# A change to a kernel

A Trainium2 kernel in Tile. Each change is traced through the code before it is run; then its result is given, and at the end why.

## The inputs

From the reference program:

~~~python
D_MODEL = 1024
BATCH = 1
SEQ = 256
DEPTH = 2
HEAD_DIM = 64
NSA_HEADS = 6
NSA_KV_GROUPS = 2
NSA_REP = NSA_HEADS // NSA_KV_GROUPS
N_BRANCH = 3
CMP_LEN = 32
CMP_STRIDE = 16
CMP_HIDDEN = 2 * HEAD_DIM
SEL_BLOCK = 64
SEL_TOP_N = 16
WINDOW = 512
NSA_Q_BLOCK = 32
MLA_HEADS = 5
MLA_Q_RANK = 256
MLA_KV_RANK = 128
MLA_NOPE_DIM = 64
MLA_ROPE_DIM = 32
MLA_V_DIM = 64
ATTN_Q_BLOCK = 128
RET_HEADS = 5
RET_CHUNK = 128
ROPE_THETA = 500000.0
PARTIAL_ROPE_DIM = HEAD_DIM // 4
RET_THETA = 10000.0
D_FF = 4 * D_MODEL
NORM_EPS = 1e-6
NEG_INF = -1e30
FORCE_SCORE = 1e9
NSA_Q_W = NSA_HEADS * HEAD_DIM
NSA_KV_W = NSA_KV_GROUPS * HEAD_DIM
NSA_GATE_W = NSA_HEADS * N_BRANCH
MLA_OUT_W = MLA_HEADS * MLA_V_DIM
RET_W = RET_HEADS * HEAD_DIM
MIX_WIDTH = NSA_Q_W + MLA_OUT_W + RET_W
IN_SIZES = (NSA_Q_W, NSA_KV_W, NSA_KV_W, NSA_KV_W, NSA_KV_W, NSA_KV_W, NSA_KV_W, NSA_GATE_W,
            MLA_Q_RANK, MLA_KV_RANK, MLA_ROPE_DIM, RET_W, RET_W, RET_W, RET_W)
def setup_inputs(seed: int = 0) -> dict:
    key = jax.random.key(seed)
    ks = jax.random.split(key, 24)
    def nrm(k, shape, scale):
        return scale * jax.random.normal(k, shape, F32)
    def gain(k, shape):
        return 1.0 + 0.02 * jax.random.normal(k, shape, F32)
    offs = jax.random.randint(ks[1], (BATCH, 1), 0, 4096)
    positions = (jnp.arange(SEQ, dtype=jnp.int32)[None, :] + offs).astype(jnp.int32)
    return {
        'x': nrm(ks[0], (BATCH, SEQ, D_MODEL), 1.0),
        'positions': positions,
        'ln1_gain': gain(ks[2], (DEPTH, D_MODEL)),
        'w_in': nrm(ks[3], (DEPTH, D_MODEL, N_IN), D_MODEL ** -0.5),
        'cmp_pos_k': nrm(ks[4], (DEPTH, CMP_LEN, HEAD_DIM), 0.1),
        'cmp_w1_k': nrm(ks[5], (DEPTH, CMP_LEN * HEAD_DIM, CMP_HIDDEN), (CMP_LEN * HEAD_DIM) ** -0.5),
        'cmp_w2_k': nrm(ks[6], (DEPTH, CMP_HIDDEN, HEAD_DIM), CMP_HIDDEN ** -0.5),
        'cmp_pos_v': nrm(ks[7], (DEPTH, CMP_LEN, HEAD_DIM), 0.1),
        'cmp_w1_v': nrm(ks[8], (DEPTH, CMP_LEN * HEAD_DIM, CMP_HIDDEN), (CMP_LEN * HEAD_DIM) ** -0.5),
        'cmp_w2_v': nrm(ks[9], (DEPTH, CMP_HIDDEN, HEAD_DIM), CMP_HIDDEN ** -0.5),
        'mla_q_norm': gain(ks[10], (DEPTH, MLA_Q_RANK)),
        'mla_w_uq': nrm(ks[11], (DEPTH, MLA_Q_RANK, MLA_HEADS * (MLA_NOPE_DIM + MLA_ROPE_DIM)), MLA_Q_RANK ** -0.5),
        'mla_kv_norm': gain(ks[12], (DEPTH, MLA_KV_RANK)),
        'mla_w_ukv': nrm(ks[13], (DEPTH, MLA_KV_RANK, MLA_HEADS * (MLA_NOPE_DIM + MLA_V_DIM)), MLA_KV_RANK ** -0.5),
        'ret_gn_gain': gain(ks[14], (DEPTH, RET_HEADS, HEAD_DIM)),
        'w_out': nrm(ks[15], (DEPTH, MIX_WIDTH, D_MODEL), MIX_WIDTH ** -0.5),
        'ln2_gain': gain(ks[16], (DEPTH, D_MODEL)),
        'w_up': nrm(ks[17], (DEPTH, D_MODEL, D_FF), D_MODEL ** -0.5),
        'w_down': nrm(ks[18], (DEPTH, D_FF, D_MODEL), D_FF ** -0.5),
        'final_gain': gain(ks[19], (D_MODEL,)),
    }
def setup_inputs(seed=0):
    import zlib
    import numpy as np
    out = dict(_drawn_inputs(seed))
    spreads = {}
    factors = {'ln1_gain': 2.82,
     'cmp_pos_k': 8.0,
     'mla_q_norm': 8.0,
     'mla_kv_norm': 8.0,
     'ret_gn_gain': 6.718,
     'final_gain': 8.054,
     'cmp_pos_v': 6.319,
     'ln2_gain': 5.424}
    for name, (base, spread) in spreads.items():
        noise = np.random.default_rng([zlib.crc32(name.encode()), seed]).standard_normal(out[name].shape)
        drawn = base * np.exp(spread * noise) if base else spread * noise
        out[name] = __import__('jax').numpy.asarray(drawn.astype(out[name].dtype))
    for name, factor in factors.items():
        out[name] = (out[name] * factor).astype(out[name].dtype)
    return out
~~~

## The kernel

This version passes the check below. Parts that the changes do not touch are left out, as marked.

~~~python
from contextlib import ExitStack
import concourse.bass as bass
import concourse.tile as tile
from concourse import mybir
from concourse._compat import with_exitstack
F32 = mybir.dt.float32
F32R = mybir.dt.float32r
I32 = mybir.dt.int32
AF = mybir.ActivationFunctionType
ALU = mybir.AluOpType
AX = mybir.AxisListType
P = 128
D = 1024
S = 256
DEPTH = 2
DFF = 4096
EPS = 1e-6
BIG = 3e38
O_Q, O_KC, O_VS, O_A, O_R = 0, 384, 768, 1152, 1586
W_A = 434
C_ID, C_INV, N_C0 = 0, 128, 176
C_TRI, C_CM, C_VALID, C_BLK, C_DEC, N_C1 = 0, 384, 416, 417, 801, 801 + 5 * 256
MAGIC = 12582912.0
PI_LO = 3.1415925
def _parts():
    import math
    from decimal import Decimal, getcontext
    getcontext().prec = 40
    two_pi = 2.0 * math.pi
    pi = Decimal("3.14159265358979323846264338327950288419716939937510")
    def cut(v, lsbs):
        out = []
        for lsb in lsbs:
            k = int(v / Decimal(lsb))
            out.append(float(Decimal(k) * Decimal(lsb)))
            v -= Decimal(k) * Decimal(lsb)
        out.append(float(v))
        return out
    big = cut(2 * pi * 2048, [4.0, 2.0 ** -10])
    small = cut(2 * pi, [2.0 ** -9, 2.0 ** -21])
    return big, small, two_pi
# ... lines 42 to 68 left out
):
    nc = tc.nc
    const = ctx.enter_context(tc.tile_pool(name="const", bufs=1))
    p1 = ctx.enter_context(tc.tile_pool(name="p1", bufs=1))
    p2 = ctx.enter_context(tc.tile_pool(name="p2", bufs=2))
    rawp = ctx.enter_context(tc.tile_pool(name="rawp", bufs=4))
    splitp = ctx.enter_context(tc.tile_pool(name="splitp", bufs=5))
    accp = ctx.enter_context(tc.tile_pool(name="accp", bufs=4, space=bass.MemoryType.PSUM))
    wkp = ctx.enter_context(tc.tile_pool(name="wkp", bufs=4, space=bass.MemoryType.PSUM))
    def acc(name):
        return accp.tile([P, 512], F32, name=name, tag="acc")
    def wk(name):
        return wkp.tile([P, 512], F32, name=name, tag="wk")
    def scr(name, shape, dtype=F32):
        return p2.tile(shape, dtype, name=name, tag="s", bufs=7)
    def prob(name, shape, dtype=F32):
        return p2.tile(shape, dtype, name=name, tag="pr", bufs=6)
    def probT(name, shape, dtype=F32):
        return p2.tile(shape, dtype, name=name, tag="pT", bufs=4)
    def split(hi, lo, src):
        nc.scalar.copy(out=hi, in_=src)
        nc.vector.tensor_sub(lo, src, hi.bitcast(F32))
    def mm3(o, a, b, start, stop):
        nc.tensor.matmul(o, a[1], b[0], start=start, stop=False)
        nc.tensor.matmul(o, a[0], b[1], start=False, stop=False)
        nc.tensor.matmul(o, a[0], b[0], start=False, stop=stop)
    def bcast_row(t, row, n):
        nc.sync.dma_start(t, row.unsqueeze(0).broadcast_to([P, n]))
    xs = const.tile([P, 2, D], F32, name="xs")
    c0s = const.tile([P, N_C0], F32, name="c0s")
    c1s = const.tile([P, N_C1], F32, name="c1s")
    pos_i = const.tile([P, 2], I32, name="pos_i")
    xv = x.rearrange("o (t p) d -> p (o t) d", p=P)
    gains = {}
    def load_gain(key, row):
        g = p2.tile([P, D], F32, name=f"gain_{key}", tag="gain", bufs=1)
        bcast_row(g, row, D)
        gains[key] = g
    nc.sync.dma_start(xs[:, 0, :], xv[:, 0, :])
    load_gain("a0", ln1_gain[0])
    nc.sync.dma_start(c0s, c0)
    nc.sync.dma_start(xs[:, 1, :], xv[:, 1, :])
    nc.sync.dma_start(pos_i, positions.rearrange("o (t p) -> p (o t)", p=P))
# ... lines 112 to 116 left out
    mhalf = const.tile([P, 16], F32, name="mhalf")
    nc.gpsimd.memset(mhalf, -0.5)
    def rsqrt(o, ms):
        n = o.shape[-1]
        nc.gpsimd.tensor_tensor(o, ms, mhalf[:, 0:n], op=ALU.pow)
    tab_c = const.tile([P, 2, 112], F32, name="tab_c")
    tab_s = const.tile([P, 2, 112], F32, name="tab_s")
    def rope_tables():
        big, small, two_pi = _parts()
        nf = 48
        pos_f = p1.tile([P, 2], F32, name="pos_f", tag="pos_f")
        nc.vector.tensor_copy(pos_f, pos_i)
        rt = p1.tile([P, 7, 2, nf], F32, name="rt", tag="mid")
        ang, k1, k2, r, u, s1, s2 = (rt[:, i] for i in range(7))
        for t in range(2):
            nc.vector.tensor_scalar(ang[:, t], c0s[:, C_INV:C_INV + nf], pos_f[:, t:t + 1], None, op0=ALU.mult)
        def rounded(o, src, period):
            nc.vector.tensor_scalar(o, src, 1.0 / period, MAGIC, op0=ALU.mult, op1=ALU.add)
            nc.vector.tensor_scalar(o, o, MAGIC, None, op0=ALU.subtract)
        def less(o, k, part, src):
            nc.vector.scalar_tensor_tensor(o, in0=k, scalar=-part, in1=src, op0=ALU.mult, op1=ALU.add)
        rounded(k1, ang, two_pi * 2048.0)
        less(r, k1, big[0], ang)
        less(r, k1, big[1], r)
        rounded(k2, r, two_pi)
        less(r, k2, small[0], r)
        less(r, k2, small[1], r)
        nc.vector.tensor_scalar(u, k2, -small[2], None, op0=ALU.mult)
        less(u, k1, big[2], u)
        nc.vector.tensor_tensor(r, r, u, op=ALU.add)
        nc.vector.tensor_scalar(r, r, PI_LO, -PI_LO, op0=ALU.min, op1=ALU.max)
        nc.scalar.activation(s1, r, AF.Sin)
        nc.scalar.activation(s2, r, AF.Sin, scale=0.5)
        nc.vector.tensor_tensor(u, s2, s2, op=ALU.mult)
        nc.vector.tensor_scalar(u, u, -2.0, 1.0, op0=ALU.mult, op1=ALU.add)
        for off, sl, n in ((0, slice(0, 16, 2), 8), (16, slice(0, 16), 16), (48, slice(16, 48), 32)):
            for half in range(2):
                dst = slice(off + half * n, off + (half + 1) * n)
                nc.vector.tensor_copy(tab_c[:, :, dst], u[:, :, sl])
                nc.vector.tensor_scalar(tab_s[:, :, dst], s1[:, :, sl], 1.0 if half else -1.0, None, op0=ALU.mult)
    def rope(eng, X, t, off, n, dst, shape):
# ... lines 158 to 160 left out
        if m * 2 * n > 160:
            A, B = scr("ropeA", [P, m * 2 * n]), scr("ropeB", [P, m * 2 * n])
        else:
            A, B = (p2.tile([P, m * 2 * n], F32, name="rope" + z, tag="rs", bufs=4) for z in "AB")
# ... lines 165 to 172 left out
        full, hf = [P, *shape, 2 * n], [P, *shape, n]
# ... lines 174 to 180 left out
    def prep(name, loads, n):
        raw = rawp.tile([P, 2048], F32, name=f"raw_{name}", tag="raw")
        for view, src in loads:
            nc.sync.dma_start(view(raw), src)
        hs, los = [], []
        h = n // 2
        for a in range(2):
            hi = splitp.tile([P, 1024], F32R, name=f"hi{a}_{name}", tag="hi")
            lo = splitp.tile([P, 1024], F32R, name=f"lo{a}_{name}", tag="lo")
            split(hi[:, 0:h], lo[:, 0:h], raw[:, a * h:(a + 1) * h])
            hs.append(hi)
            los.append(lo)
        def part(a, b):
            i = a // h
            return hs[i][:, a - i * h:b - i * h], los[i][:, a - i * h:b - i * h]
        return part
    xT = [p1.tile([P, 8, S], F32R, name=f"xT{i}", tag=f"xT{i}") for i in range(2)]
    def norm_half(t, h, gain, ss):
        sl = slice(h * 512, (h + 1) * 512)
        xg = scr("xg", [P, 512])
        nc.vector.tensor_tensor(xg, xs[:, t, sl], gain[:, sl], op=ALU.mult)
        junk = scr("junk", [P, 512])
        nc.scalar.activation(junk, xs[:, t, sl], AF.Square, scale=1.0 / 32.0, accum_out=ss[:, t, h:h + 1])
        ps = wk("ps_xT")
        for j in range(4):
            nc.tensor.transpose(ps[:, j * P:(j + 1) * P], xg[:, j * P:(j + 1) * P], ident)
        dst = (slice(None), slice(4 * h, 4 * h + 4), slice(t * P, (t + 1) * P))
        split(xT[0][dst], xT[1][dst], ps.rearrange("p (k c) -> p k c", k=4))
    def mean_sq(ms, ss, t):
        nc.vector.scalar_tensor_tensor(ms[:, t:t + 1], in0=ss[:, t, 0:1], scalar=EPS, in1=ss[:, t, 1:2],
                                       op0=ALU.add, op1=ALU.add)
    def split_mix(mixT, k0, k1, t, src, parts=slice(None)):
        dst = (parts, slice(k0, k1), slice(t * P, (t + 1) * P))
        split(mixT[0][dst], mixT[1][dst], src)
    for l in range(DEPTH):
        L = f"l{l}_"
        ss1 = p2.tile([P, 2, 2], F32, name=L + "ss1", tag="ss1")
        ms1 = p2.tile([P, 2], F32, name=L + "ms1", tag="ms1")
        rstd = p2.tile([P, 2], F32, name=L + "rstd", tag="rstd")
# ... lines 220 to 227 left out
        mixT = [p1.tile([P, 8, S], F32R, name=f"{L}mixT{i}", tag=f"mixT{i}") for i in range(2)]
        def inproj(name, col, n, evac):
            ps = [acc(f"{L}{name}{t}") for t in range(2)]
            wv = w_in[l].rearrange("(k p) n -> p k n", p=P)
            for hf in range(2):
                w = prep(f"{L}{name}{hf}", [(
                    lambda r: r[:, 0:4 * n].rearrange("p (k n) -> p k n", k=4),
                    wv[:, 4 * hf:4 * hf + 4, col:col + n])], 4 * n)
                for t in range(2):
                    for k in range(4):
                        kt = 4 * hf + k
                        tk = slice(t * P, (t + 1) * P)
                        mm3(ps[t][:, 0:n], (xT[0][:, kt, tk], xT[1][:, kt, tk]),
                            w(k * n, (k + 1) * n),
                            start=kt == 0, stop=kt == 7)
            for t in range(2):
                evac(t, ps[t][:, 0:n])
        def scaled(o, i, t):
            nc.scalar.activation(o, i, AF.Copy, scale=rstd[:, t:t + 1])
        a_sb = [None, None]
        gate1 = [None, None]
        def evac_a(t, ps):
            a_sb[t] = scr(f"{L}a{t}", [P, W_A])
            scaled(a_sb[t], ps, t)
        inproj("A", O_A, W_A, evac_a)
        if l == 0:
            rope_tables()
        nrm = p2.tile([P, 4], F32, name=L + "nrm", tag="nrm")
        nc.sync.dma_start(nrm[:, 0:2], mla_q_norm[l].rearrange("(k p) -> p k", p=P))
        nc.sync.dma_start(nrm[:, 2:3], mla_kv_norm[l].rearrange("(k p) -> p k", p=P))
        ukv = mla_w_ukv[l].rearrange("p (h z d) -> p z h d", h=5, z=2)
        mraw = rawp.tile([P, 3, 640], F32, name=L + "mraw", tag="raw")
        nc.sync.dma_start(mraw[:, 0:2, 0:480], mla_w_uq[l].rearrange("(k p) n -> p k n", p=P))
        for z in range(2):
            nc.sync.dma_start(mraw[:, 2, z * 320:(z + 1) * 320].rearrange("p (h d) -> p h d", h=5), ukv[:, z])
        uq, uk = ([splitp.tile([P, 1024], F32R, name=f"{L}{nm}{z}", tag=z) for z in ("hi", "lo")]
                  for nm in ("uq", "uk"))
        for k, n, dst in ((0, 480, [z[:, 0:480] for z in uq]), (1, 480, [z[:, 480:960] for z in uq]),
                          (2, 640, [z[:, 0:640] for z in uk])):
            nc.scalar.activation(dst[0], mraw[:, k, 0:n], AF.Copy, scale=nrm[:, k:k + 1])
            nc.vector.scalar_tensor_tensor(dst[1], in0=mraw[:, k, 0:n], scalar=nrm[:, k:k + 1],
                                           in1=dst[0].bitcast(F32), op0=ALU.mult, op1=ALU.subtract)
        if l == 0:
            nc.sync.dma_start(c1s, c1)
        qkT = p1.tile([96, 10, S], F32, name=L + "qkT", tag="big")
        vm = []
        for t in range(2):
            a = a_sb[t]
            gate1[t] = p1.tile([P, 18], F32, name=f"{L}gate{t}", tag=f"gate{t}")
# ... lines 277 to 279 left out
            ssm = p2.tile([P, 2], F32, name="ssm", tag="ssm")
            rsm = p2.tile([P, 2], F32, name="rsm", tag="rsm")
# ... lines 282 to 302 left out
            v = p1.tile([P, 5, 64], F32, name=f"{L}vm{t}", tag=f"vm{t}")
# ... lines 304 to 309 left out
            A, B = rope(nc.gpsimd, a[:, 402:434].unsqueeze(1), t, 16, 16, None, (1,))
# ... lines 311 to 321 left out
        for t in range(2):
# ... lines 323 to 325 left out
            mm_ = p2.tile([P, 5], F32, name="mla_m", tag="mla_m")
            ls = p2.tile([P, 5], F32, name="mla_l", tag="mla_l")
# ... lines 328 to 364 left out
        w1s = [rawp.tile([P, 16, P], F32, name=f"{L}w1s{z}", tag="raw") for z in range(2)]
        w2s = p1.tile([P, 2, 64], F32, name=L + "w2s", tag="w2s")
        pos_t = p1.tile([P, 2, 2, 64], F32, name=L + "pos_t", tag="pos_t")
        kT = p1.tile([P, 528], F32, name=L + "kT", tag="kT")
        T = p1.tile([P, 2, 2, S], F32, name=L + "T", tag="mid")
        for z, (pe, w1, w2) in enumerate(((cmp_pos_k, cmp_w1_k, cmp_w2_k), (cmp_pos_v, cmp_w1_v, cmp_w2_v))):
            for b in range(2):
                nc.sync.dma_start(w1s[z][b * 64:(b + 1) * 64],
                                  w1[l, b * 1024:(b + 1) * 1024].rearrange("(a d) h -> d a h", d=64))
            nc.sync.dma_start(w2s[:, z], w2[l])
            for rep in range(8):
                nc.sync.dma_start(pos_t[rep * 16:(rep + 1) * 16, z], pe[l].rearrange("(b a) d -> a b d", b=2))
        nc.gpsimd.memset(T[64:128, :, :, S - 16:S], 0.0)
        def evac_b2(t, ps):
            kc = scr(f"{L}kc{t}", [P, 3, 2, 64])
            scaled(kc.rearrange("p a g d -> p (a g d)"), ps, t)
            X = kc[:, 0:3:2, :, 0:16]
            rope(nc.gpsimd, X, t, 0, 8, X, (2, 2))
            kp = scr("kp", [P, 2, 2, 2, 64])
            for z in range(2):
                nc.gpsimd.tensor_tensor(kp[:, z], kc[:, z].unsqueeze(2).broadcast_to([P, 2, 2, 64]),
                                        pos_t[:, z].unsqueeze(1).broadcast_to([P, 2, 2, 64]), op=ALU.add)
            ps2 = wk("ps_T")
            for j in range(4):
                nc.tensor.transpose(ps2[:, j * P:(j + 1) * P],
                                    kp.rearrange("p z g b d -> p (z g) (b d)")[:, j], ident)
            pv = ps2.rearrange("p (z g c) -> p z g c", z=2, g=2)
            nc.scalar.copy(out=T[0:64, :, :, t * P:(t + 1) * P], in_=pv[0:64])
            if t == 0:
                nc.scalar.copy(out=T[64:128, :, :, 0:112], in_=pv[64:128, :, :, 16:P])
            else:
                nc.scalar.copy(out=T[64:128, :, :, 112:240], in_=pv[64:128])
            ps3 = wk("ps_ksT")
            nc.tensor.transpose(ps3[:, 0:P], kc[:, 2].rearrange("p g d -> p (g d)"), ident)
            o = P if t == 0 else 0
            nc.vector.tensor_copy(kT[:, o:o + P], ps3[:, 0:P])
        inproj("B2", O_KC, 384, evac_b2)
        psh = wk("ps_h")
        for z in range(2):
            Tz = T[:, z].rearrange("p g c -> p (g c)")
            for a in range(16):
                nc.tensor.matmul(psh[0:32, z * P:(z + 1) * P], Tz[:, a:512:16], w1s[z][:, a, :],
                                 start=a == 0, stop=a == 15)
        hs_ = p2.tile([32, 256], F32, name="h_sb", tag="h_sb", bufs=1)
# ... lines 409 to 412 left out
        hT = p2.tile([P, 64], F32, name="hT", tag="hT", bufs=1)
        g1 = p2.tile([P, 64], F32, name="g1", tag="g1", bufs=1)
        g2 = p2.tile([P, 64], F32, name="g2", tag="g2", bufs=1)
# ... lines 416 to 420 left out
        nc.scalar.activation(g2, g1, AF.Exp, scale=-2.0 * 0.7978845608028654)
# ... lines 422 to 424 left out
        gv = p2.tile([P, 2, 3, 16], F32, name="gv", tag="gv", bufs=1)
# ... lines 426 to 433 left out
        vcb = p2.tile([96, 3, 2, 64], F32, name="vcb", tag="vcb", bufs=1)
# ... lines 435 to 437 left out
        qT = p1.tile([P, 3, S], F32, name=L + "qT", tag="qT")
        kv_sb = [None, None]
        def evac_b1(t, ps):
            q = scr("q_sb", [P, 3, 2, 64])
            scaled(q.rearrange("p r g d -> p g r d"), ps.rearrange("p (g r d) -> p g r d", g=2, r=3), t)
            qv = q.rearrange("p r g d -> p (r g) d")
            rope(nc.gpsimd, qv[:, :, 0:16], t, 0, 8, qv[:, :, 0:16], (6,))
            ps2 = wk("ps_qT")
            for r in range(3):
                nc.tensor.transpose(ps2[:, r * P:(r + 1) * P], q[:, r].rearrange("p g d -> p (g d)"), ident)
            nc.vector.tensor_copy(qT[:, :, t * P:(t + 1) * P], ps2[:, 0:384].rearrange("p (r c) -> p r c", r=3))
        def evac_b3(t, ps):
            kv = p1.tile([P, 3, P], F32, name=f"{L}kv{t}", tag=f"kv{t}")
            kv_sb[t] = kv
            scaled(kv.rearrange("p a d -> p (a d)"), ps, t)
            X = kv[:, 1].rearrange("p (g d) -> p g d", g=2)[:, :, 0:16]
            rope(nc.gpsimd, X, t, 0, 8, X, (2,))
            ps2 = wk("ps_kwT")
            nc.tensor.transpose(ps2[:, 0:P], kv[:, 1], ident)
            o = 272 + t * P
            nc.vector.tensor_copy(kT[:, o:o + P], ps2[:, 0:P])
        inproj("B1", O_Q, 384, evac_b1)
        inproj("B3", O_VS, 384, evac_b3)
        for t in range(2):
            oT = acc(f"{L}oT{t}")
            Pc = p2.tile([P, 2, 3, 16], F32, name="Pc", tag="Pc")
            nk = (t + 1) * P
            oc, ow = nk, nk + 16
            for g in range(2):
                gp = slice(g * 64, (g + 1) * 64)
                ms = p2.tile([P, 3, 3], F32, name="nsa_m", tag="nsa_m")
                ls = p2.tile([P, 3, 3], F32, name="nsa_l", tag="nsa_l")
# ... lines 470 to 519 left out
            pcT = p2.tile([96, P], F32, name="pcT", tag="pcT")
# ... lines 521 to 525 left out
        gng = p1.tile([P, 320], F32, name=L + "gng", tag="gng")
        bcast_row(gng, ret_gn_gain[l].rearrange("h d -> (h d)"), 320)
        rq, rk, rv, gs = [None] * 2, [None] * 2, [None] * 2, [None] * 2
        rT = p1.tile([P, 6, S], F32, name=L + "rT", tag="mid")
        def evac_rope(lst, nm, eng):
            def f(t, ps):
                z = scr(f"{L}{nm}{t}", [P, 5, 64])
                scaled(z.rearrange("p h d -> p (h d)"), ps, t)
                rope(eng, z, t, 48, 32, z, (5,))
                lst[t] = z.rearrange("p h d -> p (h d)")
            return f
        def evac_v(t, ps):
            rv[t] = p1.tile([P, 352], F32, name=f"{L}rv{t}", tag=f"rv{t}")
            nc.gpsimd.memset(rv[t][:, 320:352], 0.0)
            scaled(rv[t][:, 0:320], ps, t)
        def evac_g(t, ps):
            e = scr("r_e", [P, 320])
            s = p1.tile([P, 320], F32, name=f"{L}gs{t}", tag=f"gs{t}")
            scaled(s, ps, t)
            nc.gpsimd.tensor_scalar(e, s, -80.0, None, op0=ALU.max)
            nc.scalar.activation(e, e, AF.Exp, scale=-1.0)
            nc.gpsimd.tensor_scalar(e, e, 1.0, None, op0=ALU.add)
            nc.vector.reciprocal(e, e)
            nc.gpsimd.tensor_tensor(s, s, gng, op=ALU.mult)
            nc.gpsimd.tensor_tensor(s, s, e, op=ALU.mult)
            gs[t] = s
        inproj("rq", O_R, 320, evac_rope(rq, "rq", nc.vector))
        inproj("rk", O_R + 320, 320, evac_rope(rk, "rk", nc.vector))
        inproj("rg", O_R + 960, 320, evac_g)
        inproj("rv", O_R + 640, 320, evac_v)
# ... lines 556 to 565 left out
        sT = p1.tile([P, 5, 384], F32, name=L + "sT", tag="big")
# ... lines 567 to 574 left out
        for t in range(2):
# ... lines 576 to 584 left out
            mu = p2.tile([P, 5], F32, name="mu", tag="mu")
            var = p2.tile([P, 5], F32, name="var", tag="var")
# ... lines 587 to 606 left out
        load_gain(f"b{l}", ln2_gain[l])
        ss2 = p2.tile([P, 2, 2], F32, name=L + "ss2", tag="ss2")
        ms2 = p2.tile([P, 2], F32, name=L + "ms2", tag="ms2")
        rs2 = p2.tile([P, 2], F32, name=L + "rs2", tag="rs2")
        wo = w_out[l]
        won = wo[0:384].rearrange("(g r d) n -> g d r n", g=2, r=3)
        def v3(r_, ps_=slice(None), a=0, b=2):
            return r_.rearrange("p (k n) -> p k n", k=2)[ps_, a:b]
        units = [
            ((3, 4), [(lambda r_: v3(r_), wo[384:640].rearrange("(k p) n -> p k n", p=P))]),
            ((0, 1), [(lambda r_: v3(r_, slice(0, 64)), won[0][:, 0:2]),
                      (lambda r_: v3(r_, slice(64, 128)), won[1][:, 0:2])]),
            ((2, 5), [(lambda r_: v3(r_, slice(0, 64), 0, 1), won[0][:, 2:3]),
                      (lambda r_: v3(r_, slice(64, 128), 0, 1), won[1][:, 2:3]),
                      (lambda r_: v3(r_, slice(None), 1, 2), wo[640:768].unsqueeze(1))]),
            ((6, 7), [(lambda r_: v3(r_), wo[768:1024].rearrange("(k p) n -> p k n", p=P))]),
        ]
        po = [[acc(f"{L}po{t}{h}") for h in range(2)] for t in range(2)]
        ws = [prep(f"{L}wo{i}", ld, 2048) for i, (_, ld) in enumerate(units)]
        def outproj(us, t):
            for h in range(2):
                for u in us:
                    for j, kt in enumerate(units[u][0]):
                        tk = slice(t * P, (t + 1) * P)
                        sl = (j * 1024 + h * 512, j * 1024 + (h + 1) * 512)
                        mm3(po[t][h], [m[:, kt, tk] for m in mixT], ws[u](*sl),
                            start=u == 0 and j == 0, stop=u == 3 and j == 1)
        for t in range(2):
            outproj((0,), t)
        for t in range(2):
            outproj((1,), t)
        for t in range(2):
            outproj((2, 3), t)
# ... lines 640 to 646 left out
        if l + 1 < DEPTH:
            load_gain(f"a{l + 1}", ln1_gain[l + 1])
        else:
            load_gain("f", final_gain)
        pd = [[acc(f"{L}pd{t}{h}") for h in range(2)] for t in range(2)]
        wuv = w_up[l].rearrange("(k p) n -> p k n", p=P)
        wdv = w_down[l].rearrange("(k p) n -> p k n", p=P)
        NU = DFF // 256
        def up(c):
            w = prep(f"{L}wu{c}", [(lambda r_: r_.rearrange("p (k n) -> p k n", k=8),
                                    wuv[:, :, c * 256:(c + 1) * 256])], 2048)
            ps = wk("ps_up")
            for k in range(8):
                for j in range(2):
                    mm3(ps[:, j * S:(j + 1) * S], w(k * 256 + j * P, k * 256 + (j + 1) * P),
                        (xT[0][:, k, :], xT[1][:, k, :]), start=k == 0 and j == 0, stop=k == 7 and j == 1)
            r = prob("u_r", [P, 512])
            u = prob("u_u", [P, 512])
            uh = probT("u_h", [P, 512], F32R)
            ul = probT("u_l", [P, 512], F32R)
            nc.scalar.activation(r, ps, AF.Relu)
            nc.scalar.activation(uh, r, AF.Square)
            nc.vector.tensor_tensor(u, r, r, op=ALU.mult)
            nc.vector.tensor_sub(ul, u, uh.bitcast(F32))
            return uh, ul
        def down(c, us):
            w = prep(f"{L}wd{c}", [(lambda r_: v3(r_), wdv[:, 2 * c:2 * c + 2])], 2048)
            for t in range(2):
                for h in range(2):
                    for j in range(2):
                        sl = (j * 1024 + h * 512, j * 1024 + (h + 1) * 512)
                        mm3(pd[t][h], [z[:, j * S + t * P:j * S + (t + 1) * P] for z in us], w(*sl),
                            start=c == 0 and j == 0, stop=c == NU - 1 and j == 1)
        us = up(0)
# ... lines 681 to 684 left out
        ss_next = p2.tile([P, 2, 2], F32, name=L + "ssn", tag="ss1")
# ... lines 686 to 697 left out
    msf = p2.tile([P, 2], F32, name="msf", tag="ms1")
    rsf = p2.tile([P, 2], F32, name="rsf", tag="rstd")
# ... lines 700 to 708 left out
_INS = ['x', 'positions', 'ln1_gain', 'w_in', 'cmp_pos_k', 'cmp_w1_k', 'cmp_w2_k', 'cmp_pos_v', 'cmp_w1_v',
        'cmp_w2_v', 'mla_q_norm', 'mla_w_uq', 'mla_kv_norm', 'mla_w_ukv', 'ret_gn_gain', 'w_out', 'ln2_gain',
        'w_up', 'w_down', 'final_gain']
_OUTS = [((1, 256, 1024), 'float32')]
# ... lines 713 to 721 left out
    c1 = np.zeros((P, N_C1), np.float32)
# ... lines 723 to 736 left out
    key = np.arange(P)[:, None]
# ... lines 738 to 742 left out
def kernel(**inputs):
# ... lines 744 to 752 left out
    for name, a in named.items():
        arrays[name] = a
        args.append(nc.dram_tensor(name, a.shape, _mybir.dt.from_np(a.dtype), kind="ExternalInput").ap())
    for i, (shape, dtype) in enumerate(_OUTS):
        dt = _mybir.dt.from_np(_np.dtype(dtype))
        args.append(nc.dram_tensor(f"out_{i}_dram", shape, dt, kind="ExternalOutput").ap())
# ... lines 759 to 763 left out
~~~

## The check

Each version is built for the chip and then run in the instruction-level simulator with its race detector on. The run must end, and the outputs must be finite and agree with the reference within bounds. A version can fail by a data race, a semaphore race, a deadlock, NaN or inf, wrong values, a read of memory that it has not written, or a refusal by the build. The simulator fills memory that was never written with NaN and refuses most reads of bytes that still belong to an earlier tile. Tile gives a tile its slot at its first write; tiles of one tag take their slots in the order in which the code first writes them, while other ready work may be reordered; a deadlock over slots is found when the kernel is built.

## Change 1, to the kernel above

~~~diff
--- before.py
+++ after.py
@@ -20,6 +20,7 @@
 W_A = 434
 C_ID, C_INV, N_C0 = 0, 128, 176
 C_TRI, C_CM, C_VALID, C_BLK, C_DEC, N_C1 = 0, 384, 416, 417, 801, 801 + 5 * 256
+RAW, SPL, LOAD_AHEAD, SPLIT_AHEAD = 6, 6, 12, 4
 MAGIC = 12582912.0
 PI_LO = 3.1415925
 def _parts():
@@ -71,8 +72,8 @@
     const = ctx.enter_context(tc.tile_pool(name="const", bufs=1))
     p1 = ctx.enter_context(tc.tile_pool(name="p1", bufs=1))
     p2 = ctx.enter_context(tc.tile_pool(name="p2", bufs=2))
-    rawp = ctx.enter_context(tc.tile_pool(name="rawp", bufs=4))
-    splitp = ctx.enter_context(tc.tile_pool(name="splitp", bufs=5))
+    rawp = ctx.enter_context(tc.tile_pool(name="rawp", bufs=RAW))
+    splitp = ctx.enter_context(tc.tile_pool(name="splitp", bufs=SPL))
     accp = ctx.enter_context(tc.tile_pool(name="accp", bufs=4, space=bass.MemoryType.PSUM))
     wkp = ctx.enter_context(tc.tile_pool(name="wkp", bufs=4, space=bass.MemoryType.PSUM))
     def acc(name):
@@ -104,11 +105,21 @@
         g = p2.tile([P, D], F32, name=f"gain_{key}", tag="gain", bufs=1)
         bcast_row(g, row, D)
         gains[key] = g
-    nc.sync.dma_start(xs[:, 0, :], xv[:, 0, :])
-    load_gain("a0", ln1_gain[0])
+    g0 = p2.tile([1, D], F32, name="g0", tag="gain", bufs=1)
+    ones = const.tile([1, P], F32, name="ones")
+    nc.vector.memset(ones, 1.0)
+    nc.sync.dma_start(g0, ln1_gain[0:1, :])
+    nc.sync.dma_start(xs[:, 0, 0:512], xv[:, 0, 0:512])
     nc.sync.dma_start(c0s, c0)
-    nc.sync.dma_start(xs[:, 1, :], xv[:, 1, :])
-    nc.sync.dma_start(pos_i, positions.rearrange("o (t p) -> p (o t)", p=P))
+    nc.sync.dma_start(xs[:, 0, 512:D], xv[:, 0, 512:D])
+    def late_start():
+        nc.sync.dma_start(xs[:, 1, :], xv[:, 1, :])
+    def later_start():
+        nc.sync.dma_start(pos_i, positions.rearrange("o (t p) -> p (o t)", p=P))
+    gp0 = [acc(f"gp{h}") for h in range(2)]
+    for h in range(2):
+        nc.tensor.matmul(gp0[h], ones, g0[:, h * 512:(h + 1) * 512], start=True, stop=True)
+    gains["a0"] = gp0
     ident = c0s[:, C_ID:C_ID + P]
     tri = c1s[:, C_TRI:C_TRI + 384]
     valid = c1s[:, C_VALID:C_VALID + 1]
@@ -178,27 +189,179 @@
         if dst is not None:
             eng.tensor_tensor(dst, Av, Bv, op=ALU.add)
         return A, B
-    def prep(name, loads, n):
-        raw = rawp.tile([P, 2048], F32, name=f"raw_{name}", tag="raw")
-        for view, src in loads:
-            nc.sync.dma_start(view(raw), src)
-        hs, los = [], []
-        h = n // 2
-        for a in range(2):
-            hi = splitp.tile([P, 1024], F32R, name=f"hi{a}_{name}", tag="hi")
-            lo = splitp.tile([P, 1024], F32R, name=f"lo{a}_{name}", tag="lo")
-            split(hi[:, 0:h], lo[:, 0:h], raw[:, a * h:(a + 1) * h])
-            hs.append(hi)
-            los.append(lo)
-        def part(a, b):
-            i = a // h
-            return hs[i][:, a - i * h:b - i * h], los[i][:, a - i * h:b - i * h]
-        return part
+    class Stream:
+        def __init__(self):
+            self.units, self.index, self.loaded, self.done = [], {}, 0, 0
+        def add(self, key, load, split_=None):
+            self.index[key] = len(self.units)
+            self.units.append([load, split_, None, None])
+        def get(self, key):
+            i = self.index[key]
+            n = len(self.units)
+            while self.loaded < min(n, i + LOAD_AHEAD + 1):
+                u = self.units[self.loaded]
+                u[2] = u[0]()
+                self.loaded += 1
+                self.split_to(min(i + SPLIT_AHEAD + 1, self.loaded))
+            self.split_to(min(i + SPLIT_AHEAD + 1, self.loaded))
+            u = self.units[i]
+            return u[3] if u[1] else u[2]
+        def split_to(self, n):
+            while self.done < n:
+                u = self.units[self.done]
+                if u[1]:
+                    u[3] = u[1](u[2])
+                self.done += 1
+    W = Stream()
+    def raw_tile(name):
+        return rawp.tile([P, 1024], F32, name="raw_" + name, tag="raw")
+    def hilo(name):
+        return [splitp.tile([P, 1024], F32R, name=f"{z}_{name}", tag=z) for z in ("hi", "lo")]
+    def add_unit(key, pieces, n):
+        name = "_".join(str(z) for z in key)
+        def load():
+            raw = raw_tile(name)
+            for view, src in pieces:
+                nc.sync.dma_start(view(raw), src)
+            return raw
+        def split_(raw):
+            p = hilo(name)
+            split(p[0][:, 0:n], p[1][:, 0:n], raw[:, 0:n])
+            return p
+        W.add(key, load, split_)
+    def rows(ap, k):
+        return ap.rearrange("(k p) n -> p k n", p=P)[:, k]
+    KSETS = {320: ((0, 1, 2), (3, 4, 5), (6, 7)), 384: ((0, 1), (2, 3), (4, 5), (6, 7))}
+    KSETS[W_A] = KSETS[384]
+    CHUNKS = {"A": (O_A, W_A), "B2": (O_KC, 384), "B1": (O_Q, 384), "B3": (O_VS, 384), "rq": (O_R, 320),
+              "rk": (O_R + 320, 320), "rv": (O_R + 640, 320), "rg": (O_R + 960, 320)}
+    KORDER = (3, 4, 0, 1, 2, 5, 6, 7)
+    NU = DFF // 256
+    side = {}
+    def add_chunk(l, name, end=None, first=0):
+        col, n = CHUNKS[name]
+        wv = w_in[l].rearrange("(k p) n -> p k n", p=P)
+        for i, ks in list(enumerate(KSETS[n]))[first:end]:
+            m = len(ks)
+            add_unit((l, name, i), [(lambda r_, m=m, n=n: r_[:, 0:m * n].rearrange("p (k n) -> p k n", k=m),
+                                     wv[:, ks[0]:ks[-1] + 1, col:col + n])], m * n)
+    def add_side(l, name, f):
+        def load():
+            side[l, name] = f()
+        W.add((l, name), load)
+    def add_mla(l):
+        def small():
+            nrm = p2.tile([P, 4], F32, name=f"l{l}_nrm", tag="nrm")
+            nc.sync.dma_start(nrm[:, 0:2], mla_q_norm[l].rearrange("(k p) -> p k", p=P))
+            nc.sync.dma_start(nrm[:, 2:3], mla_kv_norm[l].rearrange("(k p) -> p k", p=P))
+            return nrm
+        add_side(l, "nrm", small)
+        def load_uq():
+            raw = raw_tile(f"uq{l}")
+            nc.sync.dma_start(raw[:, 0:960].rearrange("p (k n) -> p k n", k=2),
+                              mla_w_uq[l].rearrange("(k p) n -> p k n", p=P))
+            return raw
+        def load_uk():
+            raw = raw_tile(f"uk{l}")
+            ukv = mla_w_ukv[l].rearrange("p (h z d) -> p z h d", h=5, z=2)
+            for z in range(2):
+                nc.sync.dma_start(raw[:, z * 320:(z + 1) * 320].rearrange("p (h d) -> p h d", h=5), ukv[:, z])
+            return raw
+        def split_gain(name, parts):
+            def f(raw):
+                p = hilo(name)
+                nrm = side[l, "nrm"]
+                for k, a, b in parts:
+                    g = nrm[:, k:k + 1]
+                    nc.scalar.activation(p[0][:, a:b], raw[:, a:b], AF.Copy, scale=g)
+                    nc.vector.scalar_tensor_tensor(p[1][:, a:b], in0=raw[:, a:b], scalar=g,
+                                                   in1=p[0][:, a:b].bitcast(F32), op0=ALU.mult, op1=ALU.subtract)
+                return p
+            return f
+        W.add((l, "uq"), load_uq, split_gain(f"uq{l}", ((0, 0, 480), (1, 480, 960))))
+        W.add((l, "uk"), load_uk, split_gain(f"uk{l}", ((2, 0, 640),)))
+    def add_cmp(l):
+        def small():
+            w2s = p1.tile([P, 2, 64], F32, name=f"l{l}_w2s", tag="w2s")
+            pos_t = p1.tile([P, 2, 2, 64], F32, name=f"l{l}_pos_t", tag="pos_t")
+            for z, (pe, w2) in enumerate(((cmp_pos_k, cmp_w2_k), (cmp_pos_v, cmp_w2_v))):
+                nc.sync.dma_start(w2s[:, z], w2[l])
+                for rep in range(8):
+                    nc.sync.dma_start(pos_t[rep * 16:(rep + 1) * 16, z], pe[l].rearrange("(b a) d -> a b d", b=2))
+            return w2s, pos_t
+        add_side(l, "cmp", small)
+    def add_w1(l):
+        for z, w1 in enumerate((cmp_w1_k, cmp_w1_v)):
+            for i in range(2):
+                def load(z=z, w1=w1, i=i):
+                    raw = raw_tile(f"w1_{l}{z}{i}")
+                    for b in range(2):
+                        nc.sync.dma_start(
+                            raw[b * 64:(b + 1) * 64].rearrange("p (a h) -> p a h", a=8),
+                            w1[l, b * 1024 + i * 512:b * 1024 + (i + 1) * 512].rearrange("(a d) h -> d a h", d=64))
+                    return raw
+                W.add((l, "w1", z, i), load)
+    def add_out(l):
+        wo = w_out[l]
+        for kt in KORDER:
+            if kt < 3:
+                pieces = [(lambda r_, g=g: r_[g * 64:(g + 1) * 64], wo[g * 192 + kt * 64:g * 192 + (kt + 1) * 64])
+                          for g in range(2)]
+            else:
+                pieces = [(lambda r_: r_, wo[kt * P:(kt + 1) * P])]
+            add_unit((l, "wo", kt), pieces, 1024)
+    def add_up(l, c):
+        wuv = w_up[l].rearrange("(k p) n -> p k n", p=P)
+        for i in range(2):
+            add_unit((l, "wu", c, i), [(lambda r_: r_.rearrange("p (k n) -> p k n", k=4),
+                                        wuv[:, 4 * i:4 * i + 4, c * 256:(c + 1) * 256])], 1024)
+    def add_down(l, c):
+        for j in range(2):
+            add_unit((l, "wd", c, j), [(lambda r_: r_, w_down[l][(2 * c + j) * P:(2 * c + j + 1) * P])], 1024)
+    def gain_unit(l, key, row):
+        add_side(l, "gain_" + key, lambda: load_gain(key, row))
+    def gng_load(l):
+        gng = p1.tile([P, 320], F32, name=f"l{l}_gng", tag="gng")
+        bcast_row(gng, ret_gn_gain[l].rearrange("h d -> (h d)"), 320)
+        return gng
+    for l in range(DEPTH):
+        if l == 0:
+            add_chunk(l, "A", 1)
+            W.add("x1", late_start)
+            add_chunk(l, "A", 4, 1)
+            W.add("pos", later_start)
+        else:
+            add_chunk(l, "A")
+        add_mla(l)
+        add_chunk(l, "B2")
+        add_cmp(l)
+        if l == 0:
+            W.add("c1", lambda: nc.sync.dma_start(c1s, c1) and None)
+        add_chunk(l, "B1")
+        add_w1(l)
+        add_chunk(l, "B3")
+        add_chunk(l, "rq")
+        add_chunk(l, "rk")
+        add_side(l, "gng", lambda l=l: gng_load(l))
+        add_chunk(l, "rg")
+        add_chunk(l, "rv")
+        gain_unit(l, f"b{l}", ln2_gain[l])
+        add_out(l)
+        add_up(l, 0)
+        if l + 1 < DEPTH:
+            gain_unit(l, f"a{l + 1}", ln1_gain[l + 1])
+        else:
+            gain_unit(l, "f", final_gain)
+        for c in range(NU):
+            if c + 1 < NU:
+                add_up(l, c + 1)
+            add_down(l, c)
     xT = [p1.tile([P, 8, S], F32R, name=f"xT{i}", tag=f"xT{i}") for i in range(2)]
     def norm_half(t, h, gain, ss):
         sl = slice(h * 512, (h + 1) * 512)
         xg = scr("xg", [P, 512])
-        nc.vector.tensor_tensor(xg, xs[:, t, sl], gain[:, sl], op=ALU.mult)
+        gh = gain[h] if isinstance(gain, list) else gain[:, sl]
+        nc.vector.tensor_tensor(xg, xs[:, t, sl], gh, op=ALU.mult)
         junk = scr("junk", [P, 512])
         nc.scalar.activation(junk, xs[:, t, sl], AF.Square, scale=1.0 / 32.0, accum_out=ss[:, t, h:h + 1])
         ps = wk("ps_xT")
@@ -212,6 +375,9 @@
     def split_mix(mixT, k0, k1, t, src, parts=slice(None)):
         dst = (parts, slice(k0, k1), slice(t * P, (t + 1) * P))
         split(mixT[0][dst], mixT[1][dst], src)
+    for u in W.units[:W.index["x1"] + 1]:
+        u[2] = u[0]()
+        W.loaded += 1
     for l in range(DEPTH):
         L = f"l{l}_"
         ss1 = p2.tile([P, 2, 2], F32, name=L + "ss1", tag="ss1")
@@ -226,20 +392,16 @@
             mean_sq(ms1, ss1, t)
             rsqrt(rstd[:, t:t + 1], ms1[:, t:t + 1])
         mixT = [p1.tile([P, 8, S], F32R, name=f"{L}mixT{i}", tag=f"mixT{i}") for i in range(2)]
-        def inproj(name, col, n, evac):
+        def inproj(name, evac):
+            n = CHUNKS[name][1]
             ps = [acc(f"{L}{name}{t}") for t in range(2)]
-            wv = w_in[l].rearrange("(k p) n -> p k n", p=P)
-            for hf in range(2):
-                w = prep(f"{L}{name}{hf}", [(
-                    lambda r: r[:, 0:4 * n].rearrange("p (k n) -> p k n", k=4),
-                    wv[:, 4 * hf:4 * hf + 4, col:col + n])], 4 * n)
+            for i, ks in enumerate(KSETS[n]):
+                w = W.get((l, name, i))
                 for t in range(2):
-                    for k in range(4):
-                        kt = 4 * hf + k
-                        tk = slice(t * P, (t + 1) * P)
+                    tk = slice(t * P, (t + 1) * P)
+                    for j, kt in enumerate(ks):
                         mm3(ps[t][:, 0:n], (xT[0][:, kt, tk], xT[1][:, kt, tk]),
-                            w(k * n, (k + 1) * n),
-                            start=kt == 0, stop=kt == 7)
+                            [z[:, j * n:(j + 1) * n] for z in w], start=kt == 0, stop=kt == 7)
             for t in range(2):
                 evac(t, ps[t][:, 0:n])
         def scaled(o, i, t):
@@ -249,26 +411,10 @@
         def evac_a(t, ps):
             a_sb[t] = scr(f"{L}a{t}", [P, W_A])
             scaled(a_sb[t], ps, t)
-        inproj("A", O_A, W_A, evac_a)
+        inproj("A", evac_a)
         if l == 0:
             rope_tables()
-        nrm = p2.tile([P, 4], F32, name=L + "nrm", tag="nrm")
-        nc.sync.dma_start(nrm[:, 0:2], mla_q_norm[l].rearrange("(k p) -> p k", p=P))
-        nc.sync.dma_start(nrm[:, 2:3], mla_kv_norm[l].rearrange("(k p) -> p k", p=P))
-        ukv = mla_w_ukv[l].rearrange("p (h z d) -> p z h d", h=5, z=2)
-        mraw = rawp.tile([P, 3, 640], F32, name=L + "mraw", tag="raw")
-        nc.sync.dma_start(mraw[:, 0:2, 0:480], mla_w_uq[l].rearrange("(k p) n -> p k n", p=P))
-        for z in range(2):
-            nc.sync.dma_start(mraw[:, 2, z * 320:(z + 1) * 320].rearrange("p (h d) -> p h d", h=5), ukv[:, z])
-        uq, uk = ([splitp.tile([P, 1024], F32R, name=f"{L}{nm}{z}", tag=z) for z in ("hi", "lo")]
-                  for nm in ("uq", "uk"))
-        for k, n, dst in ((0, 480, [z[:, 0:480] for z in uq]), (1, 480, [z[:, 480:960] for z in uq]),
-                          (2, 640, [z[:, 0:640] for z in uk])):
-            nc.scalar.activation(dst[0], mraw[:, k, 0:n], AF.Copy, scale=nrm[:, k:k + 1])
-            nc.vector.scalar_tensor_tensor(dst[1], in0=mraw[:, k, 0:n], scalar=nrm[:, k:k + 1],
-                                           in1=dst[0].bitcast(F32), op0=ALU.mult, op1=ALU.subtract)
-        if l == 0:
-            nc.sync.dma_start(c1s, c1)
+        uq, uk = W.get((l, "uq")), W.get((l, "uk"))
         qkT = p1.tile([96, 10, S], F32, name=L + "qkT", tag="big")
         vm = []
         for t in range(2):
@@ -362,18 +508,10 @@
                         n += 1
             split_mix(mixT, 3, 5, t, om[:, 0:256].rearrange("p (k c) -> p k c", k=2))
             split_mix(mixT, 5, 6, t, om[0:64, 256:384].unsqueeze(1), slice(0, 64))
-        w1s = [rawp.tile([P, 16, P], F32, name=f"{L}w1s{z}", tag="raw") for z in range(2)]
-        w2s = p1.tile([P, 2, 64], F32, name=L + "w2s", tag="w2s")
-        pos_t = p1.tile([P, 2, 2, 64], F32, name=L + "pos_t", tag="pos_t")
+        W.get((l, "cmp"))
+        w2s, pos_t = side[l, "cmp"]
         kT = p1.tile([P, 528], F32, name=L + "kT", tag="kT")
         T = p1.tile([P, 2, 2, S], F32, name=L + "T", tag="mid")
-        for z, (pe, w1, w2) in enumerate(((cmp_pos_k, cmp_w1_k, cmp_w2_k), (cmp_pos_v, cmp_w1_v, cmp_w2_v))):
-            for b in range(2):
-                nc.sync.dma_start(w1s[z][b * 64:(b + 1) * 64],
-                                  w1[l, b * 1024:(b + 1) * 1024].rearrange("(a d) h -> d a h", d=64))
-            nc.sync.dma_start(w2s[:, z], w2[l])
-            for rep in range(8):
-                nc.sync.dma_start(pos_t[rep * 16:(rep + 1) * 16, z], pe[l].rearrange("(b a) d -> a b d", b=2))
         nc.gpsimd.memset(T[64:128, :, :, S - 16:S], 0.0)
         def evac_b2(t, ps):
             kc = scr(f"{L}kc{t}", [P, 3, 2, 64])
@@ -398,12 +536,13 @@
             nc.tensor.transpose(ps3[:, 0:P], kc[:, 2].rearrange("p g d -> p (g d)"), ident)
             o = P if t == 0 else 0
             nc.vector.tensor_copy(kT[:, o:o + P], ps3[:, 0:P])
-        inproj("B2", O_KC, 384, evac_b2)
+        inproj("B2", evac_b2)
         psh = wk("ps_h")
         for z in range(2):
             Tz = T[:, z].rearrange("p g c -> p (g c)")
             for a in range(16):
-                nc.tensor.matmul(psh[0:32, z * P:(z + 1) * P], Tz[:, a:512:16], w1s[z][:, a, :],
+                w1 = W.get((l, "w1", z, a // 8))[:, (a % 8) * P:(a % 8 + 1) * P]
+                nc.tensor.matmul(psh[0:32, z * P:(z + 1) * P], Tz[:, a:512:16], w1,
                                  start=a == 0, stop=a == 15)
         hs_ = p2.tile([32, 256], F32, name="h_sb", tag="h_sb", bufs=1)
         nc.scalar.copy(out=hs_, in_=psh[0:32, 0:256])
@@ -456,8 +595,8 @@
             nc.tensor.transpose(ps2[:, 0:P], kv[:, 1], ident)
             o = 272 + t * P
             nc.vector.tensor_copy(kT[:, o:o + P], ps2[:, 0:P])
-        inproj("B1", O_Q, 384, evac_b1)
-        inproj("B3", O_VS, 384, evac_b3)
+        inproj("B1", evac_b1)
+        inproj("B3", evac_b3)
         for t in range(2):
             oT = acc(f"{L}oT{t}")
             Pc = p2.tile([P, 2, 3, 16], F32, name="Pc", tag="Pc")
@@ -523,8 +662,6 @@
                 nc.tensor.matmul(oT[:, r * P:(r + 1) * P], vcb[:, r].rearrange("p g d -> p (g d)"), pcT,
                                  start=False, stop=r == 2)
             split_mix(mixT, 0, 3, t, oT[:, 0:384].rearrange("p (k c) -> p k c", k=3))
-        gng = p1.tile([P, 320], F32, name=L + "gng", tag="gng")
-        bcast_row(gng, ret_gn_gain[l].rearrange("h d -> (h d)"), 320)
         rq, rk, rv, gs = [None] * 2, [None] * 2, [None] * 2, [None] * 2
         rT = p1.tile([P, 6, S], F32, name=L + "rT", tag="mid")
         def evac_rope(lst, nm, eng):
@@ -546,13 +683,13 @@
             nc.scalar.activation(e, e, AF.Exp, scale=-1.0)
             nc.gpsimd.tensor_scalar(e, e, 1.0, None, op0=ALU.add)
             nc.vector.reciprocal(e, e)
-            nc.gpsimd.tensor_tensor(s, s, gng, op=ALU.mult)
+            nc.gpsimd.tensor_tensor(s, s, side[l, "gng"], op=ALU.mult)
             nc.gpsimd.tensor_tensor(s, s, e, op=ALU.mult)
             gs[t] = s
-        inproj("rq", O_R, 320, evac_rope(rq, "rq", nc.vector))
-        inproj("rk", O_R + 320, 320, evac_rope(rk, "rk", nc.vector))
-        inproj("rg", O_R + 960, 320, evac_g)
-        inproj("rv", O_R + 640, 320, evac_v)
+        inproj("rq", evac_rope(rq, "rq", nc.vector))
+        inproj("rk", evac_rope(rk, "rk", nc.vector))
+        inproj("rg", evac_g)
+        inproj("rv", evac_v)
         for t in range(2):
             ps = wk("ps_rT")
             for j, (src, o) in enumerate(((rq, 0), (rq, P), (rk, 0), (rk, P))):
@@ -604,39 +741,19 @@
                 nc.tensor.transpose(ps[:, j * P:(j + 1) * P], on[:, j * P:(j + 1) * P], ident)
             split_mix(mixT, 5, 6, t, ps[64:128, 0:P].unsqueeze(1), slice(64, 128))
             split_mix(mixT, 6, 8, t, ps[:, P:384].rearrange("p (k c) -> p k c", k=2))
-        load_gain(f"b{l}", ln2_gain[l])
         ss2 = p2.tile([P, 2, 2], F32, name=L + "ss2", tag="ss2")
         ms2 = p2.tile([P, 2], F32, name=L + "ms2", tag="ms2")
         rs2 = p2.tile([P, 2], F32, name=L + "rs2", tag="rs2")
-        wo = w_out[l]
-        won = wo[0:384].rearrange("(g r d) n -> g d r n", g=2, r=3)
-        def v3(r_, ps_=slice(None), a=0, b=2):
-            return r_.rearrange("p (k n) -> p k n", k=2)[ps_, a:b]
-        units = [
-            ((3, 4), [(lambda r_: v3(r_), wo[384:640].rearrange("(k p) n -> p k n", p=P))]),
-            ((0, 1), [(lambda r_: v3(r_, slice(0, 64)), won[0][:, 0:2]),
-                      (lambda r_: v3(r_, slice(64, 128)), won[1][:, 0:2])]),
-            ((2, 5), [(lambda r_: v3(r_, slice(0, 64), 0, 1), won[0][:, 2:3]),
-                      (lambda r_: v3(r_, slice(64, 128), 0, 1), won[1][:, 2:3]),
-                      (lambda r_: v3(r_, slice(None), 1, 2), wo[640:768].unsqueeze(1))]),
-            ((6, 7), [(lambda r_: v3(r_), wo[768:1024].rearrange("(k p) n -> p k n", p=P))]),
-        ]
         po = [[acc(f"{L}po{t}{h}") for h in range(2)] for t in range(2)]
-        ws = [prep(f"{L}wo{i}", ld, 2048) for i, (_, ld) in enumerate(units)]
-        def outproj(us, t):
+        def outproj(kts, t):
             for h in range(2):
-                for u in us:
-                    for j, kt in enumerate(units[u][0]):
-                        tk = slice(t * P, (t + 1) * P)
-                        sl = (j * 1024 + h * 512, j * 1024 + (h + 1) * 512)
-                        mm3(po[t][h], [m[:, kt, tk] for m in mixT], ws[u](*sl),
-                            start=u == 0 and j == 0, stop=u == 3 and j == 1)
-        for t in range(2):
-            outproj((0,), t)
-        for t in range(2):
-            outproj((1,), t)
-        for t in range(2):
-            outproj((2, 3), t)
+                for kt in kts:
+                    w = W.get((l, "wo", kt))
+                    mm3(po[t][h], [m[:, kt, t * P:(t + 1) * P] for m in mixT],
+                        [z[:, h * 512:(h + 1) * 512] for z in w], start=kt == KORDER[0], stop=kt == KORDER[-1])
+        for kts in ((3,), (4,), (0,), (1,), (2, 5, 6, 7)):
+            for t in range(2):
+                outproj(kts, t)
         for t in range(2):
             for h in range(2):
                 sl = slice(h * 512, (h + 1) * 512)
@@ -644,22 +761,15 @@
                 norm_half(t, h, gains[f"b{l}"], ss2)
             mean_sq(ms2, ss2, t)
             nc.vector.reciprocal(rs2[:, t:t + 1], ms2[:, t:t + 1])
-        if l + 1 < DEPTH:
-            load_gain(f"a{l + 1}", ln1_gain[l + 1])
-        else:
-            load_gain("f", final_gain)
         pd = [[acc(f"{L}pd{t}{h}") for h in range(2)] for t in range(2)]
-        wuv = w_up[l].rearrange("(k p) n -> p k n", p=P)
-        wdv = w_down[l].rearrange("(k p) n -> p k n", p=P)
-        NU = DFF // 256
         def up(c):
-            w = prep(f"{L}wu{c}", [(lambda r_: r_.rearrange("p (k n) -> p k n", k=8),
-                                    wuv[:, :, c * 256:(c + 1) * 256])], 2048)
             ps = wk("ps_up")
             for k in range(8):
+                w = W.get((l, "wu", c, k // 4))
                 for j in range(2):
-                    mm3(ps[:, j * S:(j + 1) * S], w(k * 256 + j * P, k * 256 + (j + 1) * P),
-                        (xT[0][:, k, :], xT[1][:, k, :]), start=k == 0 and j == 0, stop=k == 7 and j == 1)
+                    o = (k % 4) * 256 + j * P
+                    mm3(ps[:, j * S:(j + 1) * S], [z[:, o:o + P] for z in w], (xT[0][:, k, :], xT[1][:, k, :]),
+                        start=k == 0 and j == 0, stop=k == 7 and j == 1)
             r = prob("u_r", [P, 512])
             u = prob("u_u", [P, 512])
             uh = probT("u_h", [P, 512], F32R)
@@ -670,12 +780,12 @@
             nc.vector.tensor_sub(ul, u, uh.bitcast(F32))
             return uh, ul
         def down(c, us):
-            w = prep(f"{L}wd{c}", [(lambda r_: v3(r_), wdv[:, 2 * c:2 * c + 2])], 2048)
+            w = [W.get((l, "wd", c, j)) for j in range(2)]
             for t in range(2):
                 for h in range(2):
                     for j in range(2):
-                        sl = (j * 1024 + h * 512, j * 1024 + (h + 1) * 512)
-                        mm3(pd[t][h], [z[:, j * S + t * P:j * S + (t + 1) * P] for z in us], w(*sl),
+                        mm3(pd[t][h], [z[:, j * S + t * P:j * S + (t + 1) * P] for z in us],
+                            [z[:, h * 512:(h + 1) * 512] for z in w[j]],
                             start=c == 0 and j == 0, stop=c == NU - 1 and j == 1)
         us = up(0)
         for c in range(NU):
~~~

### Trace

1. Hunks in diff order.
- Constants: RAW=6, SPL=6, LOAD_AHEAD=12, SPLIT_AHEAD=4. `rawp` goes 4→6 and `splitp` 5→6.
- Start: `g0` [1,1024] (tag gain), `ones` [1,128], the xs loads cut up, two matmuls into `gp0` (two acc banks).
- `prep` is replaced by `Stream W`, with raw tiles now [P,1024], and by the `add_*` builders in a fixed unit order.
- `norm_half` takes a list of gains. A preload covers the units through "x1".
- `inproj` uses KSETS of 2 or 3 k-tiles.
- nrm, uq, uk, c1s, w2s, pos_t, w1, gng, the ln2 and next gains, wo, wu and wd all come from the stream.

2. Space. Raw was 4·8192 = 32768 bytes and split 2·5·4096 = 40960, together 73728. Now they are 6·4096 = 24576 and 2·6·4096 = 49152, again 73728. Printed const tiles: 8192+704+8324+8+1792+64 = 19084, plus 512 for `ones`. Printed p1 tiles (mid 6144, xT and mixT 32768, big 10240, the rest about 19150) give about 68300. p2 (s 14336, pr 12288, pT 8192, gain 4096, rs 2560, the small ones about 6000) gives about 47500. The sum is near 209100 against 212992, the roughly 208 KiB the Trainium skill's SBUF page leaves usable. Net growth is 512 bytes. Left-out tiles prevent an exact total, but the printed part leaves about 3.9 KB.

3. Start. `nc.tensor.matmul(gp0[h], ones, g0[...])` has K=1, M=128, N=512 in F32 on both sides, one full bank each, start=True. It writes 1.0·gain on all 128 partitions. `ones` is memset and g0 is loaded before it. `xs * gh` has one SBUF and one PSUM input on the Vector engine, within the one-PSUM-input rule. gp0 takes acc slots 1-2 and A takes 3-4; B2 needs gp0 released, which the norm reads do. xs[:,1] is issued by "x1" in the preload, before the layer loop reads it.

4. Stream indices for l=0: A0=0, x1=1, A1-3=2-4, pos=5, nrm=6, uq=7, uk=8, B2=9-12, cmp=13, c1=14, B1=15-18, w1=19-22, B3=23-26, rq=27-29. The preload sets loaded=2 with done=0. get(A0) loads unit 2, then `split_to(min(5,3))` splits units 0..2, skipping x1, which has no split. It goes on to load units through 12, with done=5. `get` for A0 returns the hi/lo pair.

5. Are side tiles written before their first read? pos_i (5) is issued inside get(A0), before `rope_tables`. get(A3), i=4, issues loads through 16, which includes nrm, cmp and c1. The splits of uq use `side[l,"nrm"]`, loaded at 6 before 7. c1s is thus written before MLA reads `tri`. gng sits just before rg, so get(rg) has it loaded before `evac_g`. gain_b precedes wo. The next gain lies among the MLP units, before the tail of the layer. Every read follows its write in code.

6. Views. w1 unit i, half b: rows b·1024+i·512+a·64+d, read as column block a%8 of unit a//8; for a=15 that is unit 1, block 7, row b·1024+960+d, equal to the old a=15. wo kt<3: rows g·192+kt·64, the old (g r d). KORDER starts at 3 and ends at 7, matching start and stop. wu: o=(k%4)·256+j·128 in unit k//4; k=7, j=1 gives 896..1024. wd: row tile 2c+j. KSETS widths: 868, 768 and 960, all ≤1024. The loop lambdas bind m, n, g, z, w1, i and l, or sit in a per-call scope, so late binding closes.

7. Raw slots. Loads run 12 units ahead over 6 slots. Does load i+12 close a cycle? Its slot waits for the split of the raw tile six earlier. That split waits for a hi/lo slot six pairs earlier, hence for matmuls of a still earlier unit. The waits run backwards along the stream whenever use order equals stream order.

8. Among the raw tiles, use order differs at one place: the w1 matmuls are coded before `inproj("B1")`, yet B1 is added before w1. Raw order is B1_0..3, w1_0..3, B3_0... w1_3 takes the slot of B1_1. B1_1 must be split into hi number 12 (A 1-4, uq 5, uk 6, B2 7-10, B1 11-14), which takes the slot of number 6, uk, used by MLA already. w1_0 and w1_1 take slots of uk and B2 raws or later ones, all released by splits that need at most B2's matmuls. B3_2's load may take w1_0's slot, released by the w1 matmuls, which do not need B3.

9. At get(w1_3), i=22, splits are coded to unit 26, so B3_2 is hi number 17 and takes number 11, B1_0, whose matmuls are coded much later. Between them come `hs_` copy, the Exp for g2 and other ScalarE work. Were that split put in the ScalarE queue ahead of `hs_`, then PE work coded before B1 could wait on it. Does this lock? The split has no slot and so is not ready. Tile holds order only among the hi tiles themselves; the `hs_` copy and the B1 matmuls are other ready work and go first. B1_0..3 (11..14) need slots of 5..8, released by MLA and B2. B1's accumulators need two acc slots, freed by the `split_mix` reads of `om` or by B2's evacuations. No dependency leads from B1's matmuls to B3_2.

10. Gain tag, bufs=1. b0 waits on g0's release through the two matmuls. a1's DMA is coded before b0's readers in `norm_half`, since its unit follows wu0. It waits on them; they need wo and mixT, whose loads all precede a1 in the stream. Layer 1's "f" repeats this after b1. Even an in-order sync queue gives no cycle, as DMAs behind a1 are wu1 and later. gng and w2s of layer 1 wait on finished layer 0 readers.

11. Out projection group (2,5,6,7): h=0 uses four pairs and h=1 uses them again, so 4 are held with wu0_0 and wu0_1 as 5 and 6; wu1_0 waits for kt 2. down holds two pairs. Neither exceeds 6 at a point where its own matmuls need more.

12. Races and precision. Removed blocks carried only tile dependencies; the new DMAs and splits are on tracked tiles. Pieces of one raw tile write disjoint ranges, and `split` reads 0:n, exactly the loaded width. mm3 order per bank is kept, one accumulation group each. Left-out lines could still name a removed local such as `v3`; that stays unseen.

13. Weighing: values, views and first writes agree. The riskiest access is the B3_2 split coded before B1's matmuls over six hi slots; it closes because B1's pairs need only slots 5..8 and not-ready work is passed over. The forecast is a pass, with a slot deadlock as the main residue and space after it.

Verdict before the run: it passes the check (chance of passing: 80 in 100).

### Result

The version passed the check.

## Why change 1 passed

A near version read memory that it had not written, or went out of bounds:

~~~text
RuntimeError: Attempt to read data for sbuf tensor xs_76 (id: 6) accessed memory that's uninitialized
~~~

From that version to this one:

~~~diff
--- before.py
+++ after.py
@@ -376,4 +376,7 @@
         dst = (parts, slice(k0, k1), slice(t * P, (t + 1) * P))
         split(mixT[0][dst], mixT[1][dst], src)
+    for u in W.units[:W.index["x1"] + 1]:
+        u[2] = u[0]()
+        W.loaded += 1
     for l in range(DEPTH):
         L = f"l{l}_"
~~~

The place most easily broken is the second half of `xs`. The old code loaded `xs[:, 1, :]` at the start. The change moves that DMA into `late_start`, a stream unit added as `W.add("x1", late_start)`, and a unit runs only when the stream reaches it.

In layer 0 the first printed `W.get` is in `inproj("A", evac_a)`. That comes after the norm block, whose printed tail is `mean_sq(ms1, ss1, t)`. `norm_half` reads `xs[:, t, sl]` twice, on the Vector and Scalar engines. Tile orders a read only after writes already traced, so a load traced later cannot supply it.

The line that keeps it right is `for u in W.units[:W.index["x1"] + 1]:` with `u[2] = u[0]()`. It traces A0's load and x1 before the layer loop. `W.loaded += 1` runs twice, so `get` starts at unit 2 and issues neither again.

The near version differs by this loop alone, and its message names `xs_76` as uninitialized. The message gives no index, but both t=0 pieces are still issued directly, so it can only be the t=1 half. The norm calls are left out, but the `t` in `mean_sq` supports this. The rule comes from the code's order and the checker's message.

On a chip. No chip run of this version is shown, and a pass in the simulator leaves that open.

The trace in hindsight. Step 3 decided it: "xs[:,1] is issued by "x1" in the preload, before the layer loop reads it"; step 4 rightly has `loaded=2` afterwards. Step 13 instead ranked the B3_2 split as the riskiest access.

Step 8 is false in "w1_0 and w1_1 take slots of uk and B2 raws or later ones": they are raw tiles 15 and 16 and take those of 9 and 10, B2_2 and B2_3. The conclusion stands. Step 7 is too broad in "Its slot waits for the split of the raw tile six earlier": the w1 units have no split, so a slot that held one is released by the w1 matmuls, as step 8 itself uses for B3_2.

Step 2 could not form a full total and step 12 left removed names open, both because of left-out lines. Step 9 leaned on an assumption that unready work is passed over. The pass settles for this build that space suffices, no removed name is missed and no slot deadlock arises.

To carry over. When a direct load is moved into a lazily run list of units, find the first call that runs that unit and check that it is traced before every reader, including readers that never ask the list for it.
